# A change to a kernel

A Trainium2 kernel in raw Bass. Each change is traced through the code before it is run; then its result is given, and at the end why.

## The inputs

From the reference program:

~~~python
D_MODEL = 1024
BATCH = 1
SEQ = 256
DEPTH = 1
MIX = D_MODEL // 2
GM_CHUNK = 128
GM_GROUPS = 4
GM_GW = MIX // GM_GROUPS
CONV_WIDTH = 4
LRU_BLOCKS = 8
LRU_BW = MIX // LRU_BLOCKS
LRU_C = 8.0
N_HEADS = 8
HEAD_DIM = MIX // N_HEADS
N_KV = 2
HPG = N_HEADS // N_KV
CMP_LEN = 32
CMP_STRIDE = 16
SLC_LEN = 64
SLC_TOPN = 8
WIN = 512
Q_BLOCK = 128
NSA_Q = N_HEADS * HEAD_DIM
NSA_KV = N_KV * HEAD_DIM
POOL_WINDOWS = (2, 4, 8, 16)
POOL_GROUPS = len(POOL_WINDOWS)
POOL_GW = MIX // POOL_GROUPS
N_BRANCH = 4
N_GROUPS = 4
EXPERTS_PER_GROUP = 4
N_EXPERTS = N_GROUPS * EXPERTS_PER_GROUP
EXPERT_TOPK = 2
D_EXPERT = D_MODEL // 2
EPS = 1e-6
NEG_INF = -1e30
FORCE_SCORE = 1e6
IN_SPLITS = (MIX, MIX, MIX, MIX, NSA_Q, 6 * NSA_KV, 3 * N_HEADS, MIX, N_BRANCH * D_MODEL)
N_IN = sum(IN_SPLITS)
_gather_bg = jax.vmap(jax.vmap(_gather_blocks))
DEPTH_2 = 2
CHUNK = 64
HEAD_DIM_2 = 64
NORM_EPS = 1e-6
D_RWKV = D_MODEL // 2
N_RWKV_HEADS = D_RWKV // HEAD_DIM_2
D_CONV = D_MODEL // 2
def setup_inputs(seed=0):
    out = dict(first_inputs(seed))
    for name, value in second_inputs(seed + 1).items():
        if name != "x":
            out[name + "_2"] = value
    return out
def setup_inputs(seed=0):
    import zlib
    import numpy as np
    out = dict(_drawn_inputs(seed))
    spreads = {}
    factors = {'gm_norm_g': 8.0,
     'gm_b': 2.703,
     'lru_ba': 8.0,
     'lru_bx': 8.0,
     'cmp_pe': 8.0,
     'pool_scale': 2.914,
     'router_b_expert': 4.842,
     'a_lnx_g_2': 4.844,
     'a_lnx_b_2': 3.607,
     'b_ln_g_2': 3.477,
     'b_ln_b_2': 3.665,
     'c_q_norm_g_2': 7.591,
     'c_k_norm_g_2': 8.0,
     'router_b_group': 8.0}
    for name, (base, spread) in spreads.items():
        noise = np.random.default_rng([zlib.crc32(name.encode()), seed]).standard_normal(out[name].shape)
        drawn = base * np.exp(spread * noise) if base else spread * noise
        out[name] = jnp.asarray(drawn.astype(out[name].dtype))
    for name, factor in factors.items():
        out[name] = (out[name] * factor).astype(out[name].dtype)
    return out
~~~

## The kernel

This version passes the check below. Parts that the changes do not touch are left out, as marked.

~~~python
import numpy as np
import concourse.bass as bass
from concourse import mybir
from contextlib import ExitStack
FP32 = mybir.dt.float32
BF16 = mybir.dt.bfloat16
F32R = mybir.dt.float32r
ACT = mybir.ActivationFunctionType
ALU = mybir.AluOpType
AX = mybir.AxisListType
P = 128
D = 1024
T = 256
KD = D // P
MIX = 512
MT = MIX // P
TT = T // P
# ... lines 18 to 22 left out
N_EXP = 16
D_EXP = 512
D_FF = 2816
N_HEADS, N_TYPES = 8, 3
# ... lines 27 to 32 stand in the diff
WINDOWS = (2, 4, 8, 16)
NEG = -1e30
EPS = 1e-6
GN_EPS = 1e-5 * HD
LN_EPS = 1e-5
ARENA = 26368
SIDES_2 = ["gu0", "gu1", "kk0", "kk1", "bo0", "bo1", "conv", "ln1", "ln2"] + ["f"] + [f"hs{n}" for n in range(8)]
# ... lines 40 to 53 left out
SMALL_1 = [("gm_wT", MIX), ("wa", MIX), ("wx", MIX), ("pool_w", MIX), ("gm_b", MIX), ("gm_g", MT), ("conv_w", CONV_A * MT), ("conv_b", MT),
           ("ba", MT), ("bx", MT), ("lam", MT), ("pool_s", MT), ("pe", 64), ("cw2", 128),
           ("w_gate", KD * 24), ("w_route", KD * 20), ("b_route", 20)]
DEAD_1 = 5 * MIX
# ... lines 58 to 64 stand in the diff
          ("level", len(LEVELS) * P), ("s_le_t", P), ("gram", 4 * P), ("level_t", P), ("pool_n", 4 * 16),
          ("keep", T), ("stack", HD), ("ones", P), ("eps", 4), ("desc", N_GRP),
          ("grp_at", N_GRP), ("grp_no", N_GRP)]
OFF_1, W_1 = offsets(SMALL_1)
OFF_2, W_2 = offsets(SMALL_2)
OFF_C, W_C = offsets(CONSTS)
def constants():
    c = np.zeros((P, W_C), np.float32)
    def put(name, value):
        a, w = OFF_C[name]
        c[:, a:a + w] = np.asarray(value, np.float32).reshape(P, w)
    i = np.arange(P)
    put("ident", np.eye(P))
    put("stack", i[:, None] % HD == np.arange(HD)[None, :])
    diag = np.where(i[None, :] <= i[:, None], 0.0, NEG)
    put("mask3", np.concatenate([diag, np.zeros((P, P)), diag], 1))
    put("head1", i[:, None] // HD == i[None, :] // HD)
    t = (np.arange(TT)[None, :, None] * P + i[:, None, None])
# ... lines 83 to 88 left out
    first = (i[:, None] // 2 == i[None, :] // 2) & (i[:, None] < i[None, :])
# ... lines 90 to 108 left out
SQUARE = 4
# ... lines 110 to 120 left out
    both = np.stack([g, u], 4).transpose(3, 0, 2, 1, 4, 5).reshape(-1, 2, P, UNIT)
# ... lines 122 to 129 left out
    both = np.stack([g, u], 4).transpose(3, 0, 2, 1, 4, 5).reshape(-1, 2, P, UNIT)
# ... lines 131 to 147 left out
def lay_out(a):
    a = {k: np.asarray(v) for k, v in a.items()}
    w_in = a["w_in"][0]
    first = np.concatenate([w_in[:, :3328], w_in[:, 3352:]], 1)
# ... lines 152 to 172 left out
    rows = lambda w: w.reshape(KD, P, -1).transpose(1, 0, 2)
    every = lambda v: np.broadcast_to(v.reshape(1, -1), (P, v.size))
    small_1 = pack(SMALL_1, {
        "gm_g": cols(a["gm_norm_g"][0]), "conv_w": cols(a["conv_w"][0].reshape(-1)), "conv_b": cols(a["conv_b"][0]),
        "ba": cols(a["lru_ba"][0]), "bx": cols(a["lru_bx"][0]), "lam": cols(a["lru_lambda"][0]),
        "pool_s": cols(a["pool_scale"][0]), "pe": np.concatenate([pe, pe], 1).transpose(1, 0, 2),
        "gm_wT": a["gm_ws"][0].transpose(2, 0, 1), "wa": block_diagonal(a["lru_wa"][0]),
        "wx": block_diagonal(a["lru_wx"][0]), "pool_w": a["pool_w"][0].transpose(1, 0, 2),
        "cw2": a["cmp_w2"][0].transpose(1, 2, 0, 3).reshape(P, 128), "w_gate": rows(w_in[:, 3328:3352]),
        "w_route": rows(np.concatenate([a["router_w_group"][0], a["router_w_expert"][0]], 1)),
        "gm_b": every(a["gm_b"][0]),
        "b_route": every(np.concatenate([a["router_b_group"][0], a["router_b_expert"][0]]))})
    cmp_w1 = a["cmp_w1"][0].reshape(2, 2, 2, 16, HD, HD).transpose(1, 4, 0, 3, 2, 5).reshape(P, 2 * 32 * HD)
    two = lambda v: np.concatenate([v, v]).reshape(P, 1)
    small_2 = pack(SMALL_2, {
        "mu": cols(a["a_shift_mu_2"][0]),
        "d_base": cols(a["a_decay_base_2"][0]), "i_base": cols(a["a_iclr_base_2"][0]),
        "k_k": cols(a["a_k_k_2"][0]), "k_a": cols(a["a_k_a_2"][0]), "r_k": cols(a["a_r_k_2"][0].reshape(-1)),
# ... lines 191 to 199 stand in the diff
    gains = np.stack(pre + post)
    slots = np.concatenate([T * g + np.arange(P) for g in range(N_GRP)] + [P + np.arange(P)]).astype(np.float32)
    return {"slots": np.ascontiguousarray(np.broadcast_to(slots[None], (P, N_SLOT))), "x": np.ascontiguousarray(a["x"][0]), "gains": gains, "stream": np.stack(units), "small_1": small_1,
            "cmp_w1": np.ascontiguousarray(cmp_w1), "small_2": small_2, "consts": constants()}
def build(nc, x, gains, stream, small_1, cmp_w1, small_2, consts, slots, out):
    extra = 3 * (SPARSE_STEPS - MOE_STEPS)
    n_units = stream.shape[0] + extra
    with ExitStack() as ctx:
# ... lines 208 to 210 left out
        def S(name):
            if name not in sems:
                sems[name] = ctx.enter_context(nc.semaphore("s_" + name))
            return sems[name]
# ... lines 215 to 220 left out
        X = sb("X", [P, TT, D])
# ... lines 222 to 224 left out
        H = sb("H", [P, KD, T])
        with nc.sbuf_tensor("f_lo", [P, TT, D], F32R) as f_lo:
            pass
        SQ = sb("SQ", [P, KD, T])
# ... lines 229 to 231 left out
        with nc.sbuf_tensor("arena", [P, ARENA], FP32) as arena:
# ... lines 233 to 255 left out
        bank = [ctx.enter_context(nc.psum_tensor(f"bank{n}", [P, 512], FP32)) for n in range(8)]
        sums = bank[0:4]
        def C(name):
            a, w = OFF_C[name]
            return con[:, a:a + w]
# ... lines 261 to 263 left out
        def P2(name):
            a, w = OFF_2[name]
            return sm2[:, a:a + w]
# ... lines 267 to 317 left out
        before = cut(12)
# ... lines 319 to 347 left out
        fat_s, fat_t = (tiles(cut(2 * 384), 2) for _ in range(2))
        fat_p = tiles(cut(3 * 384), 3)
        cut = Carve(arena, ARENA, SPLIT_AREA)
        fq = tiles(cut(2 * KD * T), 2 * KD)
        f_o = tiles(arena[:, cut.at:cut.at + KD * T], KD)
        f_sq, q_tok = (tiles(cut(2 * 2 * T), 2) for _ in range(2))
        f_v = tiles(cut(TT * D), TT)
        fz, fa, fe, fl, fc, fm = (cut(T) for _ in range(6))
        f_gate = SQ
# ... lines 357 to 359 left out
        neg_max, row_sum, inv_sum = small(8, 4), small(12, 4), small(16, 4)
# ... lines 361 to 370 left out
        GROUPS = (["u0", "u1", "v0", "v1", "ga0", "ga1", "re0", "re1", "q0", "q1", "kvc", "ks", "vs", "kks", "kw", "vw", "kkw",
                   "g24", "xd0", "xd1"] + [f"mg{n}" for n in range(16)])
        GI = {name: n for n, name in enumerate(GROUPS)}
# ... lines 374 to 386 left out
        SIDES = ["gm0", "gm1", "hid_halves", "hid", "kvc2", "wa0", "wa1", "wx0", "wx1", "po0", "po1"] + SIDES_2
        SI = {name: n for n, name in enumerate(SIDES)}
# ... lines 389 to 459 left out
        POSTS = [name for name in NORMS if name in SUMS and SUMS[name][1] in ("half", "whole")]
# ... lines 461 to 539 left out
        def _(pool):
            chain = [0]
            def link(ins):
                chain[0] += 1
                ins.then_inc(S("pool_chain"), 1)
                pool.wait_ge(S("pool_chain"), chain[0])
# ... lines 546 to 579 left out
            for m, w in enumerate(WINDOWS):
# ... lines 581 to 583 left out
                first = C("pool_n").rearrange("p (m t) -> p m t", m=4)[:, m, :]
# ... lines 585 to 601 left out
        def _(act):
            chain = [0]
            def link(ins):
                chain[0] += 1
                ins.then_inc(S("act_chain"), 1)
                act.wait_ge(S("act_chain"), chain[0])
            def evac(name, dst, func, scale=1.0):
                n = GI[name]
                if name in GROUPS and FULL[name][0] == "unit_used":
                    split_ahead("proj", FULL[name][1] - 1, PROJ_SPLIT)
                act.wait_ge(S(FULL[name][0]), FULL[name][1])
                src = bank[5 + n % 2][:, 0:dst.free_size()]
                if len(dst.shape) == 3:
                    src = tiles(src, dst.shape[1])
                act.activation(dst, src, func, scale=scale).then_inc(S("proj_free"), 1)
# ... lines 617 to 629 left out
            def post_sums(name):
                kind, of = SUMS[name][1], FIRST_SPLIT.get(name)
                for t in range(TT):
                    if of and t < SPLIT_EARLY[name]:
                        split(of, t)
                    if kind in ("half", "whole"):
                        at, scale = 4 * POSTS.index(name), 1.0 / 16 if kind == "half" else 1.0 / 32
                        act.wait_ge(S(sums_ready(name, t)[0]), sums_ready(name, t)[1])
                        act.activation(junk[:, t, 0:512], sums[2 * t][:, :], ACT.Square, scale=scale,
                                       accum_out=ss_p[:, 2 * t:2 * t + 1]).then_inc(S("ss_p"), 1)
                        act.wait_ge(S("fg"), at + 2 * t + 1)
                        act.activation(junk[:, t, 512:1024], sums[2 * t + 1][:, :], ACT.Square, scale=scale,
                                       accum_out=ss_p[:, 2 * t + 1:2 * t + 2]).then_inc(S("ss_p"), 1)
                    elif kind == "first":
                        act.wait_ge(S("x_moe"), t + 1)
                        act.activation(junk[:, t, 0:D], X[:, t, :], ACT.Square, scale=1.0 / 32,
                                       accum_out=ss_p[:, 2 * t:2 * t + 1]).then_inc(S("ss_f"), 1)
# ... lines 647 to 663 left out
            def pre_sums(name, t):
# ... lines 665 to 668 left out
                act.activation(SQ[:, 4 * t:4 * t + 4, :] if name == "proj" else tiles(junk[:, t, D:2 * D], 4),
                               tiles(X[:, t, :], 4), ACT.Square, scale=1.0 / 32,
                               accum_out=ss_n[:, t:t + 1]).then_inc(S("ss_n"), 1)
            def turned_in(name, t):
                tok = slice(t * P, (t + 1) * P)
                for half in range(2):
                    ks, src = slice(4 * half, 4 * half + 4), tiles(bank[turn_bank(name, t, half)][:, :], 4)
# ... lines 676 to 712 left out
            def exp(n):
# ... lines 714 to 717 left out
                for t in range(TT):
# ... lines 719 to 723 left out
                    act.activation(dst, src, ACT.Exp, bias=neg_max[:, 2 * b + t:2 * b + t + 1],
                                   accum_out=row_sum[:, 2 * b + t:2 * b + t + 1]).then_inc(S("exp_done"), 1)
# ... lines 726 to 731 left out
            def run_mg(j, half):
# ... lines 733 to 739 left out
                    act.activation(hid_c[:, :, 0:N_CMP], tiles(bank[7][:, 0:32], 2)[:, :, 0:N_CMP], gelu).then_inc(S("side_free"), 1)
# ... lines 741 to 745 left out
                if j in (7, 8, 9, 10):
                    name, dst, bias = (("wa0", th_r, hb_a), ("wa1", th_r, hb_a), ("wx0", th_i, hb_x),
                                       ("wx1", th_i, hb_x))[j - 7]
                    act.wait_ge(S("side_full"), SI[name] + 1)
                    for t in range(2):
                        m = 2 * (j % 2 == 0) + t
                        ins = act.activation(dst[:, m, :], bank[7][:, t * T:(t + 1) * T], ACT.Tanh,
                                             bias=bias[:, m:m + 1], scale=0.5)
                    ins.then_inc(S("side_free"), 1)
                if j in (11, 12):
                    name = f"po{j - 11}"
                    act.wait_ge(S("side_full"), SI[name] + 1)
                    for t in range(2):
                        m = 2 * (j - 11) + t
                        ins = act.activation(yd[:, m, :], bank[7][:, t * T:(t + 1) * T], ACT.Copy,
                                             scale=P1("pool_s")[:, m:m + 1])
# ... lines 762 to 826 left out
            def gated(name):
# ... lines 828 to 832 left out
                def silu(s, t):
# ... lines 834 to 839 left out
                    act.activation(sil[:, t, :], bank[4 + t][:, 0:UC], ACT.Silu, scale=rn[:, t:t + 1]).then_inc(S("silu"), 1)
                def hid_in(s, ts):
                    act.wait_ge(S("hid_turned"), TURN0[name] + s + ts.start + 1)
                    tok = slice(P * ts.start, P * ts.stop)
                    act.activation(hid_2[:, s % 2, :, 0, tok], tiles(bank[6][:, :], 2)[:, :, tok], ACT.Copy).then_inc(S("hid_hi"), 1)
# ... lines 845 to 871 left out
            act.activation(pp[0:HD, 12, :], pp[0:HD, 12, :], ACT.Tanh).then_inc(S("lora_in"), 1)
            act.activation(pp[:, 13, :], pp[:, 13, :], ACT.Tanh, scale=0.5).then_inc(S("lora_in"), 1)
# ... lines 874 to 877 left out
            for m in range(MT):
                act.activation(lw[:, m, :], bank[m // 2][:, (m % 2) * T:(m % 2 + 1) * T], ACT.Tanh,
                               bias=hd_base[:, m:m + 1], scale=0.5).then_inc(S("lora_out"), 1)
            for m in range(MT):
                act.activation(rate[:, m, :], bank[2 + m // 2][:, (m % 2) * T:(m % 2 + 1) * T], ACT.Tanh,
                               bias=hi_base[:, m:m + 1], scale=0.5).then_inc(S("lora_out"), 1)
            for n in range(2, 6):
                evac(f"ab{n}", pr[:, 2 * n:2 * n + 2, 1:1 + T], ACT.Copy)
            for n in range(2):
                act.wait_ge(S("side_full"), SI[f"gu{n}"] + 1)
                act.activation(gup[:, 2 * n:2 * n + 2, :], tiles(bank[7][:, :], 2), ACT.Copy).then_inc(S("side_free"), 1)
            act.wait_ge(S("logs"), 1)
            act.activation(e_p[:, :, :], e_p[:, :, :], ACT.Exp).then_inc(S("exps"), 1)
            act.activation(e_n[:, :, :], cum_l[:, :, :], ACT.Exp, scale=-1.0).then_inc(S("exps"), 1)
# ... lines 892 to 896 left out
            act.activation(e_l[:, :, :], cum_l[:, :, :], ACT.Exp).then_inc(S("exps"), 1)
# ... lines 898 to 903 left out
            act.activation(bh_tok, bank[3][:, :], ACT.Copy, scale=-1.0).then_inc(S("tok_ok"), 1)
# ... lines 905 to 923 left out
            for c in range(TT):
                act.wait_ge(S("rw_full"), 3 * c + 1)
                act.activation(rw_r, bank[4 * c][:, :], ACT.Copy).then_inc(S("rw_r"), 1)
                make_diags(DIAG_RUNS[3 * c])
                act.wait_ge(S("rw_full"), 3 * c + 2)
                act.activation(rw_u, bank[4 * c + 1][:, :], ACT.Copy).then_inc(S("rw_u"), 1)
# ... lines 930 to 934 left out
            act.activation(gn_rs, gn_sum, ACT.Sqrt, bias=C("eps")[:, 1:2], scale=1.0 / HD).then_inc(S("gn_root"), 1)
            make_diags(DIAG_RUNS[6])
            act.wait_ge(S("y_turned"), 1)
            for m in range(MT):
                act.activation(H[:, m, :], bank[m // 2][:, (m % 2) * T:(m % 2 + 1) * T], ACT.Identity,
                               bias=P2("lnx_b")[:, m:m + 1], scale=P2("lnx_g")[:, m:m + 1]).then_inc(S("gn_out"), 1)
            act.wait_ge(S("side_full"), SI["ln1"] + 1)
            act.activation(e_mean, bank[7][:, 0:T], ACT.Copy, scale=1.0 / MIX).then_inc(S("side_free"), 1)
            act.wait_ge(S("ln_centered"), 1)
            act.activation(ctmp[:, :, :], cacc[:, :, :], ACT.Square).then_inc(S("ln_sq"), 1)
            root_mean("ln2", scale=1.0 / MIX, eps=2)
            act.wait_ge(S("ln_scaled"), 1)
            for m in range(MT):
                act.activation(H[:, MT + m, :], cacc[:, m, :], ACT.Silu, bias=P2("ln_b")[:, m:m + 1],
                               scale=P2("ln_g")[:, m:m + 1]).then_inc(S("y_conv"), 1)
            act.wait_ge(S("y_conv"), MT)
            act.wait_ge(S("y_rw"), 1)
            post_sums("ffn1")
            gated("ffn1")
# ... lines 954 to 960 stand in the diff
                if n == 2:
                    act.wait_ge(S("f_dve"), AT["f_abs"])
                    act.activation(fe[f_rows, :], fa[f_rows, :], ACT.Exp, scale=-1.0).then_inc(S("f_act"), 1)
                if n == 3:
                    act.wait_ge(S("f_dve"), AT["f_one"])
                    act.activation(fl[f_rows, :], fa[f_rows, :], ACT.Ln).then_inc(S("f_act"), 1)
            def turned_out(n):
                act.wait_ge(S("side_full"), SI[f"hs{n}"] + 1)
                act.activation(fq[:, 2 * n:2 * n + 2, :], tiles(bank[7][:, :], 2), ACT.Copy,
                               scale=(qg8 if n < 4 else P2("kg"))[:, 0:1]).then_inc(S("side_free"), 1)
            for n in range(8):
# ... lines 972 to 975 left out
                act.activation(f_sq[:, n % 2, :], bank[5 + GI[f"c{n}"] % 2][:, :], ACT.Square).then_inc(S("f_sq"), 1)
                if n:
                    turned_out(n - 1)
                act.wait_ge(S("qk_ss"), n + 1)
# ... lines 980 to 1009 stand in the diff
            post_sums("end")
        @block.vector
        def _(dve):
            chain = [0]
            def link(ins):
                chain[0] += 1
                ins.then_inc(S("dve_chain"), 1)
                dve.wait_ge(S("dve_chain"), chain[0])
# ... lines 1018 to 1022 left out
            def sums_in(name, t):
                kind = SUMS[name][1]
                dve.wait_ge(S(sums_ready(name, t)[0]), sums_ready(name, t)[1])
                if kind in ("add", "first"):
                    done = "x_new" if kind == "add" else "x_moe"
                    halves = [slice(512 * half, 512 * half + 512) for half in range(2)]
                    dve.tensor_tensor(X[:, t, halves[0]], sums[2 * t][:, :], X[:, t, halves[0]], ALU.add).then_inc(S("x_half"), 1)
                    dve.tensor_tensor(X[:, t, halves[1]], sums[2 * t + 1][:, :], X[:, t, halves[1]], ALU.add).then_inc(S(done), 1)
# ... lines 1031 to 1051 left out
            def gained(name, t):
# ... lines 1053 to 1061 left out
                ins.then_inc(S("hs"), 1)
            def turned_in(name, t):
                tok = slice(t * P, (t + 1) * P)
                for half in range(2):
                    ks, src = slice(4 * half, 4 * half + 4), tiles(bank[turn_bank(name, t, half)][:, :], 4)
# ... lines 1067 to 1069 left out
                    dve.tensor_tensor(h_lo[:, ks, tok], src, h_hi[:, ks, tok].bitcast(FP32), ALU.subtract).then_inc(S("h_lo"), 1)
                    if name in WITH_H:
                        dve.tensor_copy(H[:, ks, tok], src).then_inc(S("h_32"), 1)
# ... lines 1073 to 1090 left out
            dve.wait_ge(S("proj_free"), GI["kvc"] + 1)
# ... lines 1092 to 1104 left out
            dve.wait_ge(S("proj_free"), GI["g24"] + 1)
            link(dve.tensor_scalar(gates3[:, :, :], gates3[:, :, :], 0.5, 0.5, ALU.mult, ALU.add))
            def gmlp(pair):
                dve.wait_ge(S("side_full"), SI[f"gm{pair}"] + 1)
                for t in range(2):
                    g = 2 * pair + t
                    bias = P1("gm_b")[:, g * P:(g + 1) * P].unsqueeze(1).to_broadcast([P, 2, P])
# ... lines 1112 to 1116 left out
                ins.then_inc(S("side_free"), 1)
            def compress_halves():
                dve.wait_ge(S("side_full"), SI["hid_halves"] + 1)
# ... lines 1120 to 1127 left out
                ins.then_inc(S("side_free"), 1)
            def compressed():
                dve.wait_ge(S("side_full"), SI["kvc2"] + 1)
# ... lines 1131 to 1148 left out
                    dve.scalar_tensor_tensor(att_s[:, b, :], bank[b][:, 0:384], SCALE, C("mask3"), ALU.mult, ALU.add)\
# ... lines 1150 to 1155 left out
            def soft_2(n):
                b, h, kind = n % 2, n // 3, n % 3
                dve.wait_ge(S("exp_done"), 2 * (n + 1))
                inv = inv_sum[:, 2 * b:2 * b + 2]
# ... lines 1160 to 1444 left out
            def shift(n):
                dve.wait_ge(S("proj_free"), GI[f"ab{n}"] + 1)
                two = slice(2 * n, 2 * n + 2)
# ... lines 1448 to 1510 left out
            dve.wait_ge(S("proj_free"), GI["ab8"] + 1)
# ... lines 1512 to 1528 left out
            for c in range(TT):
                for p in range(4):
                    for par in range(2):
                        job = 8 * c + 2 * p + par
                        dve.wait_ge(S("gram_full"), job + 1)
                        dve.tensor_tensor(gram[:, 8 * c + 4 * par + p, :, :], tiles(bank[par + 2 * (p % 2)][:, :], 4),
                                          tiles(C("gram"), 4), ALU.mult).then_inc(S("gram_free"), 1)
# ... lines 1536 to 1581 left out
            dve.tensor_reduce(gn_sum, ysq, AX.X, ALU.add).then_inc(S("gn_var"), 1)
            dve.wait_ge(S("gn_root"), 1)
            link(dve.reciprocal(gn_rs, gn_rs))
            dve.tensor_tensor(yh, yh, gn_rs.unsqueeze(2).to_broadcast([P, 16, HD]), ALU.mult).then_inc(S("gn_y"), 1)
# ... lines 1586 to 1588 left out
            dve.wait_ge(S("side_full"), SI["conv"] + 1)
# ... lines 1590 to 1592 left out
            ins.then_inc(S("side_free"), 1)
# ... lines 1594 to 1596 left out
            dve.wait_ge(S("side_free"), SI["ln1"] + 1)
            dve.tensor_tensor(cacc[:, :, :], cacc[:, :, :], e_mean.unsqueeze(1).to_broadcast([P, MT, T]), ALU.subtract)\
               .then_inc(S("ln_centered"), 1)
            dve.wait_ge(S("side_free"), SI["ln2"] + 1)
# ... lines 1601 to 1608 left out
            link(dve.tensor_scalar(qg8, P2("qg"), SCALE, None, ALU.mult))
            def squares_in(n):
                dve.wait_ge(S("f_sq"), n + 1)
                dve.tensor_reduce(qk_ss[:, n % 2, :], f_sq[:, n % 2, :].rearrange("p (h d) -> p h d", d=HD), AX.X, ALU.add)\
                   .then_inc(S("qk_ss"), 1)
            def scaled_out(n):
                rs = qk_rs[:, n % 2, :]
                dve.wait_ge(S("qk_root"), n + 1)
                link(dve.reciprocal(rs, rs))
                if n >= 2:
                    dve.wait_ge(S("side_full"), SI[f"hs{n - 2}"] + 1)
# ... lines 1620 to 1626 stand in the diff
                dve.wait_ge(S("side_free"), SI["f"] + 1)
                link(dve.tensor_scalar(fa[s, :], fz[s, :], -1.0, None, ALU.mult))
                dve.tensor_tensor(fa[s, :], fa[s, :], fz[s, :], ALU.max).then_inc(S("f_dve"), 1)
                link(dve.tensor_scalar(fm[s, :], fz[s, :], -1.0, 0.0, ALU.mult, ALU.max))
# ... lines 1631 to 1633 left out
            def forget_3():
                dve.wait_ge(S("f_dve"), AT["f_one"])
                link(dve.tensor_scalar(fz[s, :], fa[s, :], -1.0, None, ALU.add))
                link(dve.tensor_scalar(fc[s, :], fz[s, :], 0.0, None, ALU.is_equal))
                link(dve.tensor_tensor(fz[s, :], fz[s, :], fc[s, :], ALU.add))
                link(dve.reciprocal(fz[s, :], fz[s, :]))
                dve.wait_ge(S("f_act"), AT["f_log"])
                link(dve.tensor_tensor(fz[s, :], fl[s, :], fz[s, :], ALU.mult))
                link(dve.tensor_tensor(fz[s, :], fz[s, :], fc[s, :], ALU.add))
# ... lines 1643 to 1645 left out
                dve.tensor_tensor_scan(fc[s, :], fz[s, :], fm[s, :], 0.0, ALU.add, ALU.add).then_inc(S("f_cum"), 1)
# ... lines 1647 to 1651 left out
            split("c", 5)
            for n in range(8):
                squares_in(n)
                split("c", 6 + n)
# ... lines 1656 to 1693 stand in the diff
        @block.tensor
        def _(pe):
            def unit_ready(n, count=None):
                pe.wait_ge(S(f"unit{n % RING}"), 16 * (n // RING + 1) if count is None else count)
                return ring[:, n % RING, :].rearrange("p (k n) -> p k n", k=KD)
            def side_begin(name):
                if SI[name]:
                    pe.wait_ge(S("side_free"), SI[name])
                return bank[7]
            def halves(ps, w, x_hi, x_lo, terms):
                for a, (wp, xp) in enumerate(((0, x_hi), (1, x_hi), (0, x_lo))):
# ... lines 1705 to 1709 left out
            def x_turn(name, t):
                pe.wait_ge(S("hs"), 2 * NB[name] + t + 1)
                for half in range(2):
                    b = turn_bank(name, t, half)
                    if b == 7 and name in SIDE_BEFORE:
                        pe.wait_ge(S("side_free"), SI[SIDE_BEFORE[name]] + 1)
# ... lines 1716 to 1738 left out
            def group_begin(name):
                n = GI[name]
                if n >= 2:
                    pe.wait_ge(S("proj_free"), n - 1)
                return bank[5 + n % 2]
            def project(ps, weights, src=H):
                for k in range(KD):
                    ins = pe.matmul(ps, weights(k), src[:, k, :], start=(k == 0), stop=(k == KD - 1))
                return ins
# ... lines 1748 to 1775 left out
            for c, kind in enumerate("sw"):
# ... lines 1777 to 1783 left out
                pe.wait_ge(S("proj_free"), GI[f"k{kind}"] + 1)
# ... lines 1785 to 1797 left out
            def gmlp(pair):
# ... lines 1799 to 1805 left out
                ins.then_inc(S("side_full"), 1)
            def compress_halves():
# ... lines 1808 to 1814 left out
                ins.then_inc(S("side_full"), 1)
            def compress_hidden():
# ... lines 1817 to 1821 left out
                ins.then_inc(S("side_full"), 1)
            def compress_out():
# ... lines 1824 to 1832 left out
                ins.then_inc(S("side_full"), 1)
            def pairs(name, w, src, ready, count):
                ps = side_begin(name)
                pe.wait_ge(S(ready), count)
# ... lines 1837 to 1839 left out
                ins.then_inc(S("side_full"), 1)
# ... lines 1841 to 1859 left out
            def scores(n):
# ... lines 1861 to 1863 left out
                if n == 0:
                    pe.wait_ge(S("side_free"), SI["kvc2"] + 1)
# ... lines 1866 to 1884 left out
            def values(n):
                h, kind = n // 3, n % 3
                g, pair = h // 4, h // 2
                pe.wait_ge(S("pt_free"), n + 1)
                if n % 6 == 0 and pair >= 1:
                    pe.wait_ge(S("o_free"), pair)
# ... lines 1891 to 1907 left out
            ready = {0: ("zeroed", 1), 1: ("y_b", 1), 2: ("o_free", MT), 3: ("side_free", SI["po1"] + 1)}
            for n, y in ((0, u), (1, gate), (2, yc), (3, yd)):
                pe.wait_ge(S(ready[n][0]), ready[n][1])
                for half in range(2):
# ... lines 1912 to 1916 left out
                    for d in range(4):
                        ps = bank[2 * half + d // 2][:, (d % 2) * T:(d % 2 + 1) * T]
                        for k in range(MT):
# ... lines 1920 to 1934 stand in the diff
                    part(1, n).then_inc(S("unit_used"), 1)
                    if n == 1:
                        x_turn(then, 0)
            pe.wait_ge(S("merged"), 4)
            square("w_out", SQ, "moe")
# ... lines 1940 to 2060 left out
            def gated(name, then):
                u0, g0, last = D_UNITS[name], GU0[name], STEPS[name] - 1
                turns = [TURN0[name]]
                def gate_up(s, t):
# ... lines 2065 to 2067 left out
                    for j in range(2):
# ... lines 2069 to 2073 left out
                        for k in range(4):
                            x_hi, x_lo = (x[:, 4 * j + k, t * P:(t + 1) * P] for x in (h_hi, h_lo))
                            first, end = j == 0 and k == 0, j == 1 and k == 3
# ... lines 2077 to 2259 left out
            def conv_run():
                first = diag_at[1]
# ... lines 2262 to 2264 left out
                for j in range(first, first + DIAG_RUNS[diag_at[0]]):
# ... lines 2266 to 2270 left out
                    ins.then_inc(S("side_full" if last else "diag_used"), 1)
# ... lines 2272 to 2312 left out
            for name, src in (("ln1", cacc), ("ln2", ctmp)):
# ... lines 2314 to 2316 left out
                for m in range(MT):
                    ins = pe.matmul(ps[:, 0:T], C("ones"), src[:, m, :], start=(m == 0), stop=(m == MT - 1))
                ins.then_inc(S("side_full"), 1)
            pe.wait_ge(S("y_rw"), 1)
            pe.wait_ge(S("y_conv"), MT)
            square("ab_out", H, "ffn1")
# ... lines 2323 to 2328 left out
            x_turn("c", 1)
            keep_busy(8)
            pe.wait_ge(S("h_lo"), HI0["c"] + 4)
            for n in range(2):
# ... lines 2333 to 2340 stand in the diff
                ps = side_begin(f"hs{n}")
                pe.wait_ge(S("proj_free"), GI[f"c{n}"] + 1)
                for c in range(2):
                    for t in range(TT):
                        at = t * UC + c * P
                        ins = pe.transpose(ps[:, c * T + t * P:c * T + (t + 1) * P], q_tok[:, n % 2, at:at + P], C("ident"))
                ins.then_inc(S("side_full"), 1)
# ... lines 2348 to 2351 left out
            def gate_quarter(j):
                u, c, late = j // 4, j % 4 // 2, j % 2
                ps = group_begin(f"c{12 + u}") if j % 4 == 0 else bank[5 + GI[f"c{12 + u}"] % 2]
                w = split_ready("c", 12 + u)
                for n in range(12 * late, 12 * late + 12):
                    wp, x = ((0, h_hi), (1, h_hi), (0, h_lo))[n // KD]
                    ins = pe.matmul(ps[:, c * T:(c + 1) * T], w[wp][:, n % KD, c * P:(c + 1) * P], x[:, n % KD, :],
                                    start=(n == 0), stop=(n == 3 * KD - 1))
                if j % 4 == 3:
# ... lines 2361 to 2408 stand in the diff
    import concourse.bacc as bacc
    from concourse.bass_utils import run_bass_kernel_spmd
    nc = bacc.Bacc("TRN2", target_bir_lowering=False, num_devices=1)
# ... lines 2412 to 2420 left out
    return np.ascontiguousarray(result.results[0]["out_x"])[None]
~~~

## The check

Each version is built for the chip and then run in the instruction-level simulator with its race detector on. The run must end, and the outputs must be finite and agree with the reference within bounds. A version can fail by a data race, a semaphore race, a deadlock, NaN or inf, wrong values, a read of memory that it has not written, or a refusal by the build. The simulator fills memory that was never written with NaN and refuses most reads of bytes that still belong to an earlier tile.

## Change 1, to the kernel above

~~~diff
--- before.py
+++ after.py
@@ -27,6 +27,7 @@
 N_CMP = 15
 N_FOX = 16
 N_RW = 8
+F_COPIES = 5
 HD = 64
 CONV_A = 4
 CONV_B = 31
@@ -58,7 +59,7 @@
 SMALL_2 = [("mu", 14), ("d_base", MT), ("i_base", MT), ("k_k", MT), ("k_a", MT),
            ("r_k", MT), ("lnx_g", MT), ("lnx_b", MT), ("conv_w", CONV_B * MT), ("conv_b", MT),
            ("ln_g", MT), ("ln_b", MT), ("qg", 1), ("kg", 1), ("fb", 1), ("lora", MIX), ("gate_up", MIX),
-           ("w_f", KD * N_FOX)]
+           ("w_f", 2 * KD * N_FOX)]
 LEVELS = [1 << n for n in range(7)]
 N_INV = 4 * (len(LEVELS) - 1)
 CONSTS = [("ident", P), ("mask3", 3 * P), ("head1", P), ("cmp_add", 2 * 16), ("cmp_01", 2 * 16),
@@ -191,9 +192,9 @@
         "lnx_g": cols(a["a_lnx_g_2"][0]), "lnx_b": cols(a["a_lnx_b_2"][0]),
         "conv_w": cols(a["b_conv_w_2"][0].reshape(-1)), "conv_b": cols(a["b_conv_b_2"][0]),
         "ln_g": cols(a["b_ln_g_2"][0]), "ln_b": cols(a["b_ln_b_2"][0]), "qg": two(a["c_q_norm_g_2"][0]),
-        "kg": two(a["c_k_norm_g_2"][0]), "fb": a["c_forget_bias_2"][0].reshape(N_FOX, 1),
+        "kg": two(a["c_k_norm_g_2"][0]), "fb": np.tile(a["c_forget_bias_2"][0], F_COPIES).reshape(-1, 1),
         "lora": np.concatenate([a["a_decay_up_2"][0], a["a_iclr_up_2"][0]], 0), "gate_up": a["a_gate_up_2"][0],
-        "w_f": rows(a["c_w_in_2"][0][:, 4096:])})
+        "w_f": np.tile(rows(a["c_w_in_2"][0][:, 4096:]).reshape(P, 2, 1, 64), (1, 1, 2, 1))})
     g2 = a["norm_gains_2"]
     pre = [a["norm1_g"][0], a["norm2_g"][0], g2[0, 0], g2[0, 2], g2[0, 4], g2[1, 0], g2[1, 2], g2[1, 4]]
     post = [a["final_norm_g"], g2[0, 1], g2[0, 3], g2[0, 5], g2[1, 1], g2[1, 3], g2[1, 5]]
@@ -954,7 +955,7 @@
             post_sums("ffn2")
             gated("ffn2")
             post_sums("c")
-            f_rows = slice(0, N_FOX)
+            f_rows = slice(0, F_COPIES * N_FOX)
             for n in range(4):
                 split_ahead("c", n, C_SPLIT)
                 evac(f"c{8 + n}", f_v[:, :, n * UC:(n + 1) * UC], ACT.Copy, scale=0.5)
@@ -980,30 +981,34 @@
                 act.activation(qk_rs[:, n % 2, :], qk_ss[:, n % 2, :], ACT.Sqrt, bias=C("eps")[:, 0:1], scale=1.0 / HD)\
                    .then_inc(S("qk_root"), 1)
             split("c", 14)
-            def fox_slot(n):
-                if n < N_FOX:
-                    b = n % 2
-                    act.wait_ge(S("fmax_ok"), n + 1)
-                    if n >= 3:
-                        act.wait_ge(S("fpt_full"), n - 2)
-                    for t, (a, z) in enumerate(((0, P), (P, 3 * P))):
-                        act.activation(fat_p[:, n % 3, a:z], fat_s[:, b, a:z], ACT.Exp,
-                                       bias=neg_max[:, 2 * b + t:2 * b + t + 1],
-                                       accum_out=row_sum[:, 2 * b + t:2 * b + t + 1]).then_inc(S("fexp_done"), 1)
-                if 2 <= n < N_FOX + 2:
-                    act.wait_ge(S("fpt_full"), n - 1)
-                    if n >= 4:
-                        act.wait_ge(S("fpv_done"), n - 3)
-                    act.activation(fat_t[:, n % 2, :], bank[2 + n % 2][:, 0:384], ACT.Copy)\
-                       .then_inc(S("fpt_free"), 1)
-            for n in range(N_FOX + 3):
-                fox_slot(n)
-                if n == 1:
+            def fox_exp(n):
+                b = n % 2
+                act.wait_ge(S("fmax_ok"), n + 1)
+                if n >= 3:
+                    act.wait_ge(S("fpt_full"), n - 2)
+                for t, (a, z) in enumerate(((0, P), (P, 3 * P))):
+                    act.activation(fat_p[:, n % 3, a:z], fat_s[:, b, a:z], ACT.Exp,
+                                   bias=neg_max[:, 2 * b + t:2 * b + t + 1],
+                                   accum_out=row_sum[:, 2 * b + t:2 * b + t + 1]).then_inc(S("fexp_done"), 1)
+            def fox_weights(n):
+                act.wait_ge(S("fpt_full"), n + 1)
+                if n >= 2:
+                    act.wait_ge(S("fpv_done"), n - 1)
+                act.activation(fat_t[:, n % 2, :], bank[2 + n % 2][:, 0:384], ACT.Copy).then_inc(S("fpt_free"), 1)
+            for p in range(KD):
+                fox_exp(2 * p)
+                if p:
+                    fox_weights(2 * p - 2)
+                    fox_weights(2 * p - 1)
+                fox_exp(2 * p + 1)
+                if p == 0:
                     turned_out(7)
-                if n == 3:
+                if p == 2:
                     split("c", 15)
-                if n % 4 == 2 and n < N_FOX:
-                    evac(f"c{12 + n // 4}", f_gate[:, n // 2 - 1:n // 2 + 1, :], ACT.Tanh, scale=0.5)
+                if p % 2:
+                    evac(f"c{12 + p // 2}", f_gate[:, p - 1:p + 1, :], ACT.Tanh, scale=0.5)
+            fox_weights(N_FOX - 2)
+            fox_weights(N_FOX - 1)
             act.wait_ge(S("fo_free"), KD)
             post_sums("ffn3")
             gated("ffn3")
@@ -1620,7 +1625,7 @@
                 heads = lambda x: x.rearrange("p (h d) -> p h d", d=HD)
                 dve.tensor_tensor(heads(q_tok[:, n % 2, :]), heads(bank[5 + GI[f"c{n}"] % 2][:, :]),
                                   rs.unsqueeze(2).to_broadcast([P, 8, HD]), ALU.mult).then_inc(S("proj_free"), 1)
-            s = slice(0, N_FOX)
+            s = slice(0, F_COPIES * N_FOX)
             def forget_1():
                 dve.wait_ge(S("side_full"), SI["f"] + 1)
                 dve.tensor_scalar(fz[s, :], bank[7][s, 0:T], P2("fb")[s, :], None, ALU.add).then_inc(S("side_free"), 1)
@@ -1656,38 +1661,43 @@
                 scaled_out(n)
                 if n == 1:
                     forget_3()
-            def fox_slot(n):
-                if n < N_FOX:
-                    b = n % 2
-                    dve.wait_ge(S("fsc_full"), n + 1)
-                    if n >= 2:
-                        dve.wait_ge(S("fexp_done"), 2 * (n - 1))
-                    dve.tensor_tensor(fat_s[:, b, :], bank[b][:, 0:384], C("mask3"), ALU.add).then_inc(S("fsc_free"), 1)
-                    dve.wait_ge(S("fsc_free"), n + 1)
-                    dve.tensor_reduce(neg_max[:, 2 * b:2 * b + 1], fat_s[:, b, 0:P], AX.X, ALU.max, negate=True)
-                    dve.tensor_reduce(neg_max[:, 2 * b + 1:2 * b + 2], fat_s[:, b, P:3 * P], AX.X, ALU.max, negate=True)\
-                       .then_inc(S("fmax_ok"), 1)
-                if 1 <= n <= N_FOX:
-                    b = (n - 1) % 2
-                    dve.wait_ge(S("fexp_done"), 2 * n)
-                    inv = inv_sum[:, 2 * b:2 * b + 2]
-                    link(dve.reciprocal(inv, row_sum[:, 2 * b:2 * b + 2]))
-                    p3 = fat_p[:, (n - 1) % 3, :]
-                    for t, (a, z) in enumerate(((0, P), (P, 3 * P))):
-                        ins = dve.tensor_scalar(p3[:, a:z], p3[:, a:z], inv[:, t:t + 1], None, ALU.mult)
-                    ins.then_inc(S("fp_ok"), 1)
-                if n >= 4 and n % 2 == 0:
-                    p = (n - 4) // 2
-                    dve.wait_ge(S("fpv_done"), 2 * (p + 1))
-                    dve.wait_ge(S("proj_free"), GI[f"c{12 + p // 2}"] + 1)
-                    dve.scalar_tensor_tensor(f_o[:, p, :], f_gate[:, p, :], 1.0, bank[4][:, (p % 2) * T:(p % 2 + 1) * T],
-                                             ALU.add, ALU.mult).then_inc(S("fo_free"), 1)
-            for n in range(N_FOX + 3):
-                fox_slot(n)
-                if n == 1:
+            def fox_max(n):
+                b = n % 2
+                dve.wait_ge(S("fsc_full"), n + 1)
+                if n >= 2:
+                    dve.wait_ge(S("fexp_done"), 2 * (n - 1))
+                dve.tensor_tensor(fat_s[:, b, :], bank[b][:, 0:384], C("mask3"), ALU.add).then_inc(S("fsc_free"), 1)
+                dve.wait_ge(S("fsc_free"), n + 1)
+                dve.tensor_reduce(neg_max[:, 2 * b:2 * b + 1], fat_s[:, b, 0:P], AX.X, ALU.max, negate=True)
+                dve.tensor_reduce(neg_max[:, 2 * b + 1:2 * b + 2], fat_s[:, b, P:3 * P], AX.X, ALU.max, negate=True)\
+                   .then_inc(S("fmax_ok"), 1)
+            def fox_scale(n):
+                b = n % 2
+                dve.wait_ge(S("fexp_done"), 2 * (n + 1))
+                inv = inv_sum[:, 2 * b:2 * b + 2]
+                link(dve.reciprocal(inv, row_sum[:, 2 * b:2 * b + 2]))
+                p3 = fat_p[:, n % 3, :]
+                for t, (a, z) in enumerate(((0, P), (P, 3 * P))):
+                    ins = dve.tensor_scalar(p3[:, a:z], p3[:, a:z], inv[:, t:t + 1], None, ALU.mult)
+                ins.then_inc(S("fp_ok"), 1)
+            def fox_gated(p):
+                dve.wait_ge(S("fpv_done"), 2 * (p + 1))
+                dve.wait_ge(S("proj_free"), GI[f"c{12 + p // 2}"] + 1)
+                dve.scalar_tensor_tensor(f_o[:, p, :], f_gate[:, p, :], 1.0, bank[4][:, (p % 2) * T:(p % 2 + 1) * T],
+                                         ALU.add, ALU.mult).then_inc(S("fo_free"), 1)
+            for p in range(KD):
+                if p >= 2:
+                    fox_gated(p - 2)
+                fox_max(2 * p)
+                fox_max(2 * p + 1)
+                fox_scale(2 * p)
+                fox_scale(2 * p + 1)
+                if p == 0:
                     split("c", 14)
-                if n == 4:
+                if p == 2:
                     split("c", 15)
+            fox_gated(KD - 2)
+            fox_gated(KD - 1)
             norms("ffn3")
             gated("ffn3")
             norms("end")
@@ -1920,15 +1930,24 @@
                             ins = pe.matmul(ps, w[:, k, d * P:(d + 1) * P], y[:, k, :], start=(k == 0),
                                             stop=(k == MT - 1))
                     ins.then_inc(S("unit_used"), 1)
-            def square(name, src, then):
-                def part(t, n):
+            def square(name, src, then, early=None):
+                def part(t, n, ks=range(KD)):
                     tok, half = slice(t * P, (t + 1) * P), (n % 2) * UC
                     w = unit_ready(D_UNITS[name] + n)
-                    for k in range(KD):
+                    for k in ks:
                         ins = pe.matmul(sums[2 * t + n // 2][:, half:half + UC], src[:, k, tok], w[:, k, :], start=(k == 0),
                                         stop=(k == KD - 1))
                     return ins
-                for n in range(SQUARE):
+                first = 0
+                if early is not None:
+                    whole, between, ready = early
+                    ready(whole - 1)
+                    part(0, 0, range(whole))
+                    between()
+                    ready(KD - 1)
+                    part(0, 0, range(whole, KD))
+                    first = 1
+                for n in range(first, SQUARE):
                     ins = part(0, n)
                 ins.then_inc(S("sums_0"), 1)
                 for n in range(SQUARE):
@@ -2333,8 +2352,8 @@
                 split_tokens(bank[5 + GI[f"c{8 + n}"] % 2], "c", n, range(1, 2))
             pe.wait_ge(S("h_32"), H32["c"] + 4)
             ps = side_begin("f")
-            w_f = P2("w_f").rearrange("p (k n) -> p k n", k=KD)
-            project(ps[0:N_FOX, 0:T], lambda k: w_f[:, k, :]).then_inc(S("side_full"), 1)
+            w_f = P2("w_f").rearrange("p (a n) -> p a n", a=2)
+            project(ps[0:F_COPIES * N_FOX, 0:T], lambda k: w_f[:, k // 4, 16 * (k % 4):16 * (k % 4) + F_COPIES * N_FOX]).then_inc(S("side_full"), 1)
             for n in range(2, 4):
                 split_tokens(group_begin(f"c{8 + n}"), "c", n)
             def turn_heads(n):
@@ -2361,48 +2380,64 @@
                     ins.then_inc(S("unit_used"), 1)
             pe.wait_ge(S("f_cum"), 1)
             pe.wait_ge(S("proj_free"), GI["c11"] + 1)
-            def fox_slot(n):
-                if n < N_FOX:
-                    h = slice(HD * (n % 2), HD * (n % 2) + HD)
-                    if n >= 2:
-                        pe.wait_ge(S("fsc_free"), n - 1)
-                    pe.wait_ge(S("side_free"), SI[f"hs{4 + n // 4}"] + 1)
-                    pick = C("ident")[0:N_FOX, n:n + 1].to_broadcast([N_FOX, P])
-                    for t in range(TT):
-                        ps = bank[n % 2][:, P * t:P * t + P + P * t]
-                        pe.matmul(ps, fq[h, n // 2, t * P:(t + 1) * P], fq[h, KD + n // 2, 0:P * (t + 1)], start=True, stop=False)
-                        ins = pe.matmul(ps, pick, fc[0:N_FOX, 0:P * (t + 1)], start=False, stop=True)
-                    ins.then_inc(S("fsc_full"), 1)
-                if 2 <= n < N_FOX + 2:
-                    b = n % 2
-                    pe.wait_ge(S("fp_ok"), n - 1)
-                    if n >= 4:
-                        pe.wait_ge(S("fpt_free"), n - 3)
-                    for a in range(3):
-                        ins = pe.transpose(bank[2 + b][:, a * P:(a + 1) * P], fat_p[:, (n - 2) % 3, a * P:(a + 1) * P],
-                                           C("ident"))
-                    ins.then_inc(S("fpt_full"), 1)
-                if n >= 3:
-                    h, b = n - 3, (n - 3) % 2
-                    pe.wait_ge(S("fpt_free"), n - 2)
-                    pair = h // 2
-                    if h % 2 == 0 and pair >= 1:
-                        pe.wait_ge(S("fo_free"), pair)
-                    o = bank[4][HD * (h % 2):HD * (h % 2) + HD, (pair % 2) * T:(pair % 2) * T + T]
-                    pe.matmul(o, f_v[:, 0, h * HD:(h + 1) * HD], fat_t[:, b, 0:T], start=True, stop=False)
-                    pe.matmul(o[:, P:T], f_v[:, 1, h * HD:(h + 1) * HD], fat_t[:, b, T:T + P], start=False, stop=True)\
-                        .then_inc(S("fpv_done"), 1)
-            for n in range(N_FOX + 3):
-                fox_slot(n)
-                if n == 1:
+            def fox_scores(p):
+                pe.wait_ge(S("side_free"), SI[f"hs{4 + p // 2}"] + 1)
+                if p:
+                    pe.wait_ge(S("fsc_free"), 2 * p)
+                for t in range(TT):
+                    keys = slice(0, P * (t + 1))
+                    ps = [bank[par][:, P * t:P * t + P + P * t] for par in range(2)]
+                    for par in range(2):
+                        h = slice(HD * par, HD * par + HD)
+                        pe.matmul(ps[par], fq[h, p, t * P:(t + 1) * P], fq[h, KD + p, keys], start=True, stop=False)
+                    for par in range(2):
+                        r, n = slice(HD * par, HD * par + N_FOX), HD * par + 2 * p + par
+                        pick = C("ident")[r, n:n + 1].to_broadcast([N_FOX, P])
+                        ins = pe.matmul(ps[par], pick, fc[r, keys], start=False, stop=True)
+                        if t == TT - 1:
+                            ins.then_inc(S("fsc_full"), 1)
+            def fox_turn(n):
+                pe.wait_ge(S("fp_ok"), n + 1)
+                if n >= 2:
+                    pe.wait_ge(S("fpt_free"), n - 1)
+                for a in range(3):
+                    ins = pe.transpose(bank[2 + n % 2][:, a * P:(a + 1) * P], fat_p[:, n % 3, a * P:(a + 1) * P], C("ident"))
+                ins.then_inc(S("fpt_full"), 1)
+            def fox_values(p):
+                if p:
+                    pe.wait_ge(S("fo_free"), p - 1)
+                pe.wait_ge(S("fpt_free"), 2 * p + 2)
+                for t in range(TT):
+                    for par in range(2):
+                        n = 2 * p + par
+                        o = bank[4][HD * par:HD * par + HD, (p % 2) * T + t * P:(p % 2) * T + T]
+                        ins = pe.matmul(o, f_v[:, t, n * HD:(n + 1) * HD], fat_t[:, par, 2 * t * P:T + t * P],
+                                        start=(t == 0), stop=(t == 1))
+                        if t:
+                            ins.then_inc(S("fpv_done"), 1)
+            def out_ready(k):
+                pe.wait_ge(S("fo_free"), k + 1)
+            for p in range(KD):
+                fox_scores(p)
+                if p == 0:
+                    gate_quarter(0)
                     turn_heads(7)
-                if n in (1, 2):
-                    gate_quarter(2 * n - 1)
-                    gate_quarter(2 * n)
-                elif n < 14:
-                    gate_quarter(n + 2 if n else 0)
-            pe.wait_ge(S("fo_free"), KD)
-            square("c_out", f_o, "ffn3")
+                    gate_quarter(1)
+                    continue
+                if p == KD - 1:
+                    fox_turn(2 * p - 2)
+                    fox_turn(2 * p - 1)
+                gate_quarter(2 * p)
+                if p < KD - 1:
+                    fox_turn(2 * p - 2)
+                    fox_turn(2 * p - 1)
+                    gate_quarter(2 * p + 1)
+                fox_values(p - 1)
+            gate_quarter(2 * KD - 1)
+            for n in (N_FOX - 2, N_FOX - 1):
+                fox_turn(n)
+            tail_values = lambda: fox_values(KD - 1)
+            square("c_out", f_o, "ffn3", early=(KD - 2, tail_values, out_ready))
             gated("ffn3", "end")
 INPUTS = ["x", "gains", "stream", "small_1", "cmp_w1", "small_2", "consts", "slots"]
 def kernel(**inputs):
~~~

### Trace

1. Hunks in order.
- `F_COPIES = 5`: a new constant.
- `SMALL_2`: `w_f` grows from 128 to 256 columns.
- `lay_out`: `fb` is tiled to 80 rows; `w_f` is laid out as [128, 2, 2, 64].
- ACT: `f_rows` becomes 0:80.
- ACT: `fox_exp` and `fox_weights`, in pairs; `split("c", 15)` and the `evac` calls move; `fat_s`, `fat_p`, `fat_t`, banks 2 and 3.
- DVE: `s` becomes 0:80; `bank[7]`, `fz`, `fa`, `fm`, `fc`.
- DVE: `fox_max`, `fox_scale`, `fox_gated`; banks 0, 1, 4, `neg_max`, `row_sum`.
- PE: `square` gains `early`; `sums[0]`.
- PE: the `f` projection writes 80 partitions.
- PE: `fox_scores`, `fox_turn`, `fox_values`; `fsc_*`, `fpt_*`, `fpv_done`, `fo_free`; bank 4.

2. Forget weights. Half a of `w_f` holds k = 4a..4a+3 as 64 columns, twice. The slice `16 * (k % 4):16 * (k % 4) + 80` ends at 128 at most. For k%4 = 1 it holds blocks 1, 2, 3, 0, 1. Rows 0:16 and 64:80 thus get the right k; rows 16:64 get finite mixtures. `fb` row 64+j is bias j. `pick` for par 1 is `ident[64:80, 64 + 2p + 1]`, which is one at row 64 + 2p + 1, and `fc[64:80]` starts on the same partition. Rows 0:80 of `fc` are written by the scan over `s`. The rows used are right.

3. Scores. For p=0 there is no wait; for p=3 `fsc_free >= 6` covers the reads of heads 4 and 5 from banks 0 and 1. The two row tiles write different banks. Each bank has one group open at a time. `fsc_full` rises once per head, on the last matmul of that bank. The `hs` index 4 + p//2 holds `fq[KD + p]`: p=7 gives `hs7`, tiles 14 and 15. This closes.

4. Softmax buffers. `fox_max(n)` waits `fexp_done >= 2(n-1)`, the end of exp n-2, before `fat_s[b]` and `neg_max` are rewritten. Does `fox_exp(n)` overwrite `row_sum[b]` before the reciprocal of head n-2 has read it? It waits `fmax_ok >= n+1`, and `fox_max(n)` follows the `link` in `fox_scale(n-2)`. `fat_p[n % 3]` is guarded by `fpt_full >= n-2`, the transpose of head n-3. `fat_t` is guarded by `fpv_done >= n-1`, which for n=2 is 1: the t=1 matmul of par 0, the last reader of slot 0. These hold.

5. Cycles. ACT trip p: exp(2p) needs turn(2p-3), issued in PE trip p-1. weights(2p-2) needs turn(2p-2), which needs scale(2p-2) of DVE trip p-1. exp(2p+1) needs turn(2p-2). DVE `fox_gated(p-2)` needs values(p-2) from PE trip p-1, and the evac of group 12+(p-2)//2. For p=2 that is ACT trip 1, after `gate_quarter(3)` in PE trip 1. For `c15`: `gate_quarter(12)` is in PE trip 6, split in trip 2; `gate_quarter(15)` follows values(6), which needs weights(13) in ACT trip 7, before `evac("c15")`. `fox_gated(6)` needs that evac, and `ready(5)` needs only gated(5). The waits inside `split` and `split_ready` are left out. The printed lines hold no cycle.

6. The wait in `fox_values`. The old code had `pe.wait_ge(S("fo_free"), pair)` before writing pair `pair` into bank 4. The new line is `pe.wait_ge(S("fo_free"), p - 1)`. `fo_free` reaches k+1 when `fox_gated(k)` ends. So values(p) now waits for gated(p-2), the last reader of the same half, `(p % 2) * T`. The bytes are safe: values(p) writes columns 256·(p%2) onward, gated(p-1) reads the other 256.

7. Is the bank safe? Both halves are the 512 fp32 columns of `bank[4]`. gated(p-1) reads all 128 partitions; values(p) writes partitions 0:64 and 64:128. The Trainium skill, PSUM — Partial Sum Buffer, states that two engines on one bank and quadrant at once collide even on disjoint columns, and that the guard must go by bank. So some other wait must order the pair.
- values(1), PE trip 2, against gated(0): values(1) follows `fox_turn(2)`, `fox_turn(3)` with `fp_ok >= 4` (DVE trip 1), and `fpt_free >= 4`, weights(3) in ACT trip 2. weights(3) comes after `fox_exp(4)`, which waits `fmax_ok >= 5`. `fox_max(4)` stands in DVE trip 2 after `fox_gated(0)`, and its reduce follows `dve.wait_ge(S("fsc_free"), 5)` on the add issued after gated(0). The chain runs through the DVE queue, which the same page calls strict FIFO.
- Middle, values(4) against gated(3): `fpt_free >= 10` is weights(9), ACT trip 5, after exp(10), after max(10), after gated(3) at the head of DVE trip 5. Same chain.
- values(6) against gated(5): weights(13), exp(14), max(14), gated(5) in trip 7. Same chain.
The link gated(p-1) → next add is queue order, not a semaphore of its own; the passing code's explicit wait is gone there.

8. The last trip, values(7) against gated(6). It runs as `between()`. Before it, PE has waited `ready(whole - 1)`: whole = 6, `out_ready(5)`, `fo_free >= 6`, the end of gated(5). Inside, `fo_free >= 6` again, and `fpt_free >= 16`. weights(14) and weights(15) follow `evac("c15")` on ACT and need `fpt_full >= 16`, from `fp_ok >= 16`, scale(15). `fox_gated(6)` comes after scale(15) on DVE, so no wait of PE or ACT lies downstream of it. gated(6) starts once `fpv_done >= 14` and `proj_free` covers `c15`. After that evac, ACT issues weights(14) and weights(15), then PE writes bank 4 columns 256:512, while DVE reads columns 0:256. `fo_free >= 7` is never awaited before values(7); the next wait is `ready(KD - 1)`, `fo_free >= 8`, after it. Nothing orders the PE write and the DVE read of bank 4.

9. The early part of `square`. `part(0, 0, range(6))` writes `sums[0]`, which is bank 0. Its last score read, head 14, precedes scale(15), awaited by `fox_turn(15)`; the add was waited on by `fsc_free`. It reads `f_o[0:6]` under `fo_free >= 6`. The group stays open across values(7), whose `start` clears bits in bank 4 only. k = 6, 7 follow `fo_free >= 8`. Banks 2 and 3 are written after `fpt_free >= 16`. This part holds.

10. Values accumulation. t=0 writes 256 columns from `fat_t[0:256]`; t=1 adds to the upper 128 from `fat_t[256:384]`. The two pars use different quadrants, so one `start` leaves the other's bits alone.

11. Weighing. Layout, values and the printed wait graph hold. The one open place is step 8: values(7) and gated(6) touch bank 4 from two engines with no chain between them, on every schedule. They touch different columns, so the result depends on the conflict being judged by bank; in time the copies by ACT would often let the read finish first, and the numbers would be right. The forecast is a PSUM bank conflict reported as a data race.

Verdict before the run: it fails with a data race (chance of passing: 27 in 100).

### Result

The version failed with a data race.

~~~text
PsumBankConflict: PSUM bank conflict (core 0): PE WRITE(bank4) and the earlier DVE READ(bank4) both use PSUM bank 4, partitions 0-31, and nothing orders them: the earlier instruction is DVE instruction #1264 and engine PE is only synchronized with DVE instructions through #1263.
Prior Instruction I-5788 : DVE TensorScalarPtr wait:S[s_proj_free]>=63 out=[dt.float32@arena_set+22016:[[26368, 128], [1, 256]]] in=[dt.float32@SQ_set+1536:[[2048, 128], [1, 256]], 1, dt.float32@bank4_set:[[512, 128], [1, 256]]] op0=AluOpType.add reverse0=False op1=AluOpType.mult reverse1=False apply_transpose=False is_tensor_scalar_addr=False is_scalar_tensor_tensor=True is_tensor_tensor_scan=False negate_second_output=False  update:S[s_fo_free]++1
Current Instruction I-14781 :  PE Matmult wait:S[s_fpt_free]>=16 out=[dt.float32@bank4_set+256:[[512, 64], [1, 256]]] in=[dt.float32@sm1_set+768:[[3164, 128], [1, 256]], dt.float32@arena_set+23424:[[26368, 128], [1, 64]]] start_tensor_calc=True stop_tensor_calc=False tile_size=(128, 64) tile_position=(0, 0) 
~~~

## Trying a fix

Step 8 found it: the DVE read #1264 is `fox_gated(6)`, columns 0:256; the PE write at offset 256 under `fpt_free` 16 is `fox_values(7)`. `p - 1` lets it pass at 6. The wait needs `p`, covering the bank's last reader for every pair.

~~~diff
--- before.py
+++ after.py
@@ -2406,5 +2406,5 @@
             def fox_values(p):
                 if p:
-                    pe.wait_ge(S("fo_free"), p - 1)
+                    pe.wait_ge(S("fo_free"), p)
                 pe.wait_ge(S("fpt_free"), 2 * p + 2)
                 for t in range(TT):
~~~

`fo_free` reaches 7 only when `fox_gated(6)` ends, so `fox_values(7)` follows the read. `fox_gated(6)` needs values(6) and the `c15` evac, both independent of values(7): no cycle. For earlier pairs step 7's chain already implies the wait. `ready(5)` and the early products stay ahead of it. What remains is a fault hidden behind the stop, in the end of `c_out` or in `ffn3`, or a numeric one in the forget weights; neither looks likely. Chance of passing: 91 in 100.

The patched version passed the check.

The run confirms the one-line wait in the simulator; the patched version was not run on a chip. The patch cures the fault: values(7) now follows gated(6) through that reader's own increment. It takes away only the freedom of the two to overlap; the early products for k 0 to 5 stay. For p 1 to 6 step 7's chain already gave that order. "for every pair" is too wide: under `if p:`, pair 0 has no such wait.

## Why change 1 failed

The rule is in the Trainium skill, PSUM — Partial Sum Buffer: two engines on one bank and quadrant must be ordered, even on disjoint columns. Before the change `pe.wait_ge(S("fo_free"), pair)` gave that order.

On a chip, overlap raises `PSUM_COLLISION` and the reader gets wrong data. Two ACT copies lie between `evac("c15")` and the write, so whether the accesses overlap in time is not run.

The trace in hindsight. Step 8 decided it, naming the pair, the missing count and the bank from the code alone. In step 3, "For p=0 there is no wait" holds for `fsc_free` only, since the `side_free` wait stands before `if p:`. In step 8, "no wait of PE or ACT lies downstream of it" holds only for the waits before values(7): `ready(KD - 1)` on PE and `act.wait_ge(S("fo_free"), KD)` come later and do wait for gated(6).

Step 7 left a doubt about gated(p-1) ordered only through DVE queue order. The message names the last pair, and values(1) to values(6) precede it on PE, so the checker likely accepted those chains. Step 11's doubt, whether the conflict is judged by bank, is settled by the message. Step 5 rested on the left-out `split` and `split_ready` waits; the patched version ran to its end in the simulator without a deadlock. No second fault showed.

To carry over. When a wait that guards a PSUM bank is loosened, check that accesses of two engines to one bank and quadrant are still ordered, even where their columns differ, as with a buffer that alternates halves of a bank. Run the last trip by hand, since a chain that runs through the next loop trip is missing there.
